# A change to a kernel

A Trainium2 kernel in raw Bass. Each change is traced through the code before it is run; then its result is given, and at the end why.

## The inputs

From the reference program:

~~~python
D_MODEL = 1024
BATCH = 1
SEQ = 256
DEPTH = 2
DA_HEADS = 4
DA_HEAD_DIM = 64
DA_QK_WIDTH = DA_HEADS * 2 * DA_HEAD_DIM
DA_WIDTH = DA_HEADS * 2 * DA_HEAD_DIM
MLA_HEADS = 8
MLA_Q_RANK = 256
MLA_KV_RANK = 128
MLA_NOPE = 64
MLA_ROPE = 32
MLA_V = 64
MLA_QK = MLA_NOPE + MLA_ROPE
MLA_WIDTH = MLA_HEADS * MLA_V
SSM_D_INNER = D_MODEL
SSM_HEAD_DIM = 64
SSM_HEADS = SSM_D_INNER // SSM_HEAD_DIM
SSM_GROUPS = 4
SSM_STATE = 128
SSM_CONV = 4
SSM_CHUNK = 128
SSM_CONV_DIM = SSM_D_INNER + 2 * SSM_GROUPS * SSM_STATE
FFN_DIM = 2816
FFN_CONV = 3
REL_BUCKETS = 32
REL_MAX_DIST = 128
ROPE_THETA = 10000.0
Q_BLOCK = 128
EPS = 1e-6
_IN_SIZES = (DA_QK_WIDTH, DA_QK_WIDTH, DA_WIDTH, MLA_Q_RANK, MLA_KV_RANK, MLA_ROPE,
             SSM_D_INNER, SSM_CONV_DIM, SSM_HEADS, 3 * D_MODEL)
IN_COLS = sum(_IN_SIZES)
_IN_OFFSETS = tuple(int(v) for v in np.cumsum(_IN_SIZES)[:-1])
f32 = jnp.float32
DEPTH_2 = 1
HEAD_DIM = 64
MIX_WIDTH = D_MODEL
A_WIDTH = A_HEADS * HEAD_DIM
def setup_inputs(seed=0):
    out = dict(first_inputs(seed))
    for name, value in second_inputs(seed + 1).items():
        if name != "x":
            out[name + "_2"] = value
    return out
def setup_inputs(seed=0):
    import zlib
    import numpy as np
    out = dict(_drawn_inputs(seed))
    spreads = {}
    factors = {'norm_mix': 3.187,
     'da_q_norm': 8.0,
     'da_k_norm': 5.042,
     'da_subln': 3.604,
     'mla_q_a_norm': 6.997,
     'mla_kv_a_norm': 5.219,
     'mla_q_norm': 5.474,
     'mla_k_norm': 8.0,
     'ssm_conv_b': 3.344,
     'ssm_norm': 2.969,
     'q_norm_g_2': 7.758,
     'k_norm_g_2': 4.533,
     'out_norm_a_g_2': 25.531,
     'out_norm_b_g_2': 25.237,
     'router_group_b_2': 33.344,
     'router_expert_b_2': 51.016,
     'final_norm_g_2': 7.548,
     'norm2_g_2': 8.0}
    for name, (base, spread) in spreads.items():
        noise = np.random.default_rng([zlib.crc32(name.encode()), seed]).standard_normal(out[name].shape)
        drawn = base * np.exp(spread * noise) if base else spread * noise
        out[name] = __import__('jax').numpy.asarray(drawn.astype(out[name].dtype))
    for name, factor in factors.items():
        out[name] = (out[name] * factor).astype(out[name].dtype)
    return out
~~~

## The kernel

This version passes the check below. Parts that the changes do not touch are left out, as marked.

~~~python
from contextlib import ExitStack
import numpy as np
import concourse.bass as bass
from concourse import mybir
F32 = mybir.dt.float32
I32 = mybir.dt.int32
ALU = mybir.AluOpType
ACT = mybir.ActivationFunctionType
AX = mybir.AxisListType.X
P = 128
D = 1024
SEQ = 256
T = SEQ // P
KT = D // P
DEPTH = 2
# ... lines 16 to 25 left out
LAM_INIT = [0.8 - 0.6 * float(np.exp(-0.3 * l)) for l in range(DEPTH)]
# ... lines 27 to 34 left out
EXPERTS = GROUPS * EPG
PAIRS, AT_ONCE = EXPERTS // 2, 2
# ... lines 37 to 55 left out
K_END = K_GRP + 4
K_ROW = K_END
K_END = K_ROW + 4
# ... lines 59 to 64 left out
def packed_inputs(v):
    columns = lambda x: np.asarray(x, np.float32).reshape(-1, P).T
    vectors = np.zeros((P, X_END), np.float32)
    for l in range(DEPTH):
# ... lines 69 to 81 left out
    spread = np.concatenate([np.concatenate([np.asarray(v[name][l], np.float32).reshape(-1) for name in
                                             ("mla_q_norm", "mla_k_norm", "ssm_dt_bias", "ssm_a_log", "ssm_d", "da_lambda")])
                             for l in range(DEPTH)])[None]
# ... lines 85 to 93 left out
def shape_constants():
# ... lines 95 to 124 left out
    count = np.zeros((SEQ, SEQ))
    for window, dil in ((128, 1), (512, 4), (2048, 16)):
        r = window // (2 * dil)
        same = (t[:, None] % dil) == (t[None, :] % dil)
        count += same & (np.abs(t[:, None] // dil - t[None, :] // dil) <= r)
    lnc = np.where(count > 0, np.log(np.maximum(count, 1)), NEG)
# ... lines 131 to 139 left out
assert DEPTH == 2 and ADA_ORDER[-ADA_AHEAD:] == list(range(ADA_AHEAD))
# ... lines 141 to 144 left out
STATIC = PAIRS * PAIR_CHUNKS
# ... lines 146 to 148 left out
UNITS = 6 * DEPTH
CHUNKS = [(l, name) for l in range(DEPTH) for name in LAYER_CHUNKS if l + 1 < DEPTH or name not in [f"ada{i}" for i in range(ADA_AHEAD)]]
# ... lines 151 to 154 left out
X_COLS, X_COLS2, X_C = 0, DEPTH * 384, DEPTH * 384 + W_END
# ... lines 156 to 175 left out
MU = Use(MID_USES, [DEPTH * n for n in LU.per_full], [1 + DEPTH * n for n in LU.per_turn])
# ... lines 177 to 186 left out
def program(nc, a, consts, put_rows, out):
    ctx = ExitStack()
    with ctx:
        def sb(name, shape, dt=F32):
            return ctx.enter_context(nc.sbuf_tensor(name, [P] + shape, dt))[:]
        def sem(name):
            return ctx.enter_context(nc.semaphore(name))
# ... lines 194 to 206 left out
        kc = sb("kc", [K_END])
        ones = sb("ones", [P])
# ... lines 209 to 212 left out
        cols, cols2 = shaped(vectors[:, X_COLS:X_COLS2], DEPTH, 384), vectors[:, X_COLS2:X_C]
        rows = sb("rows", [DEPTH, R_END])
# ... lines 215 to 237 left out
        S = view(0, 1024)
# ... lines 239 to 353 left out
        acc = [ctx.enter_context(nc.psum_tensor(f"acc{b}", [P, 1024], F32))[:] for b in range(2)]
        aux = ctx.enter_context(nc.psum_tensor("aux", [P, 1024], F32))[:]
        aux2 = ctx.enter_context(nc.psum_tensor("aux2", [P, 512], F32))[:]
        pmod = ctx.enter_context(nc.psum_tensor("pmod", [P, 512], F32))[:]
        three_banks = [aux[:, 0:512], aux[:, 512:1024], aux2]
        ident = kc[:, K_ID:K_ID + P]
        tri = kc[:, K_TRI:K_TRI + P]
# ... lines 361 to 365 left out
        ada_done = sem("ada_done")
# ... lines 367 to 403 left out
        tok_t, tok_out, x_last, fin_ready, stored = (sem(n) for n in ("tok_t", "tok_out", "x_last", "fin_ready", "stored"))
# ... lines 405 to 447 left out
        def _(sp):
            sp.dma_start(xT, a["x_features"]).then_inc(x_in, 16)
            sp.dma_start(kc, consts[:, 0:K_END]).then_inc(kc_in, 16)
# ... lines 451 to 484 left out
            sp.wait_ge(*release_of(DEPTH - 1, "bc1"))
# ... lines 486 to 490 left out
            sp.wait_ge(*release_of(DEPTH - 1, "ada11"))
# ... lines 492 to 498 left out
                w, c0, c1 = {"m_qa": ("w_in_2", 0, 512), "m_kva": ("w_in_2", 512, 768), "m_qb": ("w_in_2", 768, 1280),
                             "m_kb": ("w_in_2", 1280, 1792), "m_vb": ("w_in_2", 1792, 2304),
                             "m_wo0": ("w_out_2", 0, 512), "m_wo1": ("w_out_2", 512, 1024)}[name]
                sp.dma_start(shaped(ring[:, s, 0:KT * (c1 - c0)], KT, c1 - c0),
                             a[w].rearrange("l (k p) n -> p (l k) n", p=P)[:, :, c0:c1]).then_inc(landed[s], 16)
                if name == "m_kb":
                    expert_load(0)
            mid_done("m_kb", 2)
            expert_load(1)
            mid_done("m_vb", 2)
            expert_load(2)
            sp.wait_ge(t2_out, 6)
            expert_load(3)
            sp.wait_ge(oT_out, 2)
            expert_load(4)
            expert_load(5)
            mid_done("m_wo0", 4)
            expert_load(6)
            mid_done("m_wo1", 4)
            expert_load(7)
            for n in range(W_SLOTS, STATIC):
                sp.wait_ge(spent, n - W_SLOTS + 1)
                expert_load(n)
            sp.wait_ge(routed, 1)
            trips = sp.value_load(meta[0:1, 0:1], min_val=1, max_val=OVER)
            with sp.Fori(0, trips) as i:
                expert = sp.value_load(meta[0:1, bass.ds(i + 1, 1)], min_val=0, max_val=EXPERTS - 1)
                for c in range(LOOP_CHUNKS):
                    sp.wait_ge(spent, i * LOOP_STEP + (STATIC + c - W_SLOTS + 1))
                    s = (STATIC + c) % W_SLOTS
                    sp.dma_start(slots8[s], expert_source(expert, c)).then_inc(expert_in[s], 16)
            for half in range(2):
                sp.wait_ge(fin_ready, half + 1)
                sp.dma_start(out[0, 0:P, 512 * half:512 * half + 512], fin[:, 0, 512 * half:512 * half + 512]).then_inc(stored, 16)
            sp.wait_ge(stored, 16 * 4)
        @block.tensor
        def _(pe):
            def transposes(ins_outs, signal):
                for src, dst in ins_outs:
                    n = src.shape[0]
# ... lines 539 to 544 stand in the diff
                        pe.wait_ge(x_sq, 2 * before + k // 2 + 1)
                    mm = pe.matmul(aux2[:, 0:SEQ], ones, squared[:, k, :], start=(k == 0), stop=(k == KT - 1))
                mm.then_inc(x_ss, 1)
            norm_sum(0)
            early = acc[0][:, 0:512]
            def bias_group(g):
                pe.wait_ge(step_ready, 2 * g + 2)
                if g >= 2:
                    pe.wait_ge(bias_out, g - 1)
                for j in range(4):
                    mm = pe.matmul(acc[1][32 * j:32 * j + 32, 512 * (g % 2):512 * (g % 2) + 512], tab.rearrange("p h g -> p (h g)"),
                                   steps[(2 * g + j // 2) % STEP_BUFFERS][:, 512 * (j % 2):512 * (j % 2) + 512], start=True, stop=True)
                    if j % 2:
                        mm.then_inc(bias_full, 1)
            pe.wait_ge(c_ready, 1)
            for i in range(ADA_AHEAD):
                pe.wait_ge(landed[i], 16)
                for k in range(2):
                    for j in range(4):
                        mm = pe.matmul(early[32 * j:32 * j + 32, :], cwide[:, 2 * i + k, :], ring[:, i, 2048 * k + 512 * j:2048 * k + 512 * j + 512],
                                       start=(i == 0 and k == 0), stop=(i == 3 and k == 1))
                mm.then_inc(*((part_ready, 3), (dn_done, 5), (part_ready, 1), (dn_done, 1))[i])
                if i == 3:
                    pe.drain().then_inc(early_full, 1)
                for g in GROUPS_OF_LOAD[i]:
                    bias_group(g)
            pe.wait_ge(kc_in, 16)
            pe.wait_ge(early_out, 1)
# ... lines 573 to 578 stand in the diff
                    pe.wait_ge(landed[s], value)
                    return ring[:, s, :]
                def open_acc(use):
                    b = LU.buf[use]
                    pe.wait_ge(acc_free[b], l * LU.per_turn[b] + LU.turn[use])
                def feature_piece(use, j, w, c0, x, fresh=None):
                    n = w.shape[1]
                    for k in range(n):
                        if fresh is not None:
                            pe.wait_ge(h_ready, fresh + k + 1)
                        mm = pe.matmul(acc[LU.buf[use]][:, SEQ * j:SEQ * j + SEQ], w[:, k, c0:c0 + P], x[:, k, :],
                                       start=(k == 0), stop=(k == n - 1))
                    mm.then_inc(acc_full[LU.buf[use]], 1)
                def token_piece(use, t, at, w, x, signal=True, fresh=None):
                    n, width = w.shape[1], w.shape[2]
                    for k in range(n):
                        if fresh is not None:
                            pe.wait_ge(h_ready, fresh + k + 1)
                        mm = pe.matmul(acc[LU.buf[use]][:, at:at + width], x[:, k, P * t:P * t + P], w[:, k, :],
                                       start=(k == 0), stop=(k == n - 1))
                    if signal:
                        mm.then_inc(acc_full[LU.buf[use]], 1)
                def token_chunk(name, width=512, fresh=None):
                    w = shaped(arrived(name)[:, 0:KT * width], KT, width)
                    open_acc(name)
                    for t in range(T):
                        token_piece(name, t, 512 * t, w, hT, fresh=fresh if t == 0 else None)
                def gate_pieces(name, first, last, fresh=None):
                    w = shaped(arrived(name), KT, 512)
                    if first == 0:
                        open_acc(name)
                    for j in range(first, last):
                        feature_piece(name, j, w, P * j, hT, fresh=fresh if j == 0 else None)
                token_chunk("q", fresh=2 * KT * l)
                token_chunk("k")
                token_chunk("v")
                token_chunk("ml", ML_W + SM_H)
                pe.wait_ge(qk_n, l + 1)
# ... lines 617 to 629 stand in the diff
                for t in range(T):
                    open_acc(f"uq{t}")
                    token_piece(f"uq{t}", t, 0, wq[:, :, 0:512], cT, signal=False)
                    token_piece(f"uq{t}", t, 512, wq[:, :, 512:768], cT)
                for t in range(T):
                    open_acc(f"ukv{t}")
                    token_piece(f"ukv{t}", t, 0, wkv[:, :, 0:512], cT[:, 2:3, :], signal=False)
                    token_piece(f"ukv{t}", t, 512, wkv[:, :, 512:1024], cT[:, 2:3, :])
                pe.wait_ge(dt_ready, l + 1)
                for t in range(T):
                    mm = pe.matmul(pmod[:, 48 + SM_H * t:48 + SM_H * (t + 1)], tri, da[:, t, :], start=True, stop=True)
                mm.then_inc(cs_full, 1)
                def da_unit(n):
                    return [(0, 0, 4, 1), (1, 0, 2, 2), (1, 2, 2, 2)][n]
                def ml_unit(n):
                    return [(0, 0, 8, 1), (1, 0, 4, 2), (1, 4, 4, 2)][n]
                def da_scores(n):
                    t, h0, nh, nk = da_unit(n)
                    for i in range(nh):
                        for m in range(2):
                            mm = pe.matmul(aux[:, 512 * m + P * nk * i:512 * m + P * nk * (i + 1)],
                                           qTa[64 * m:64 * m + 64, h0 + i, P * t:P * t + P],
                                           kTa[64 * m:64 * m + 64, h0 + i, 0:P * nk], start=True, stop=True)
                    mm.then_inc(s_full, 1)
                def ml_scores(n):
                    t, h0, nh, nk = ml_unit(n)
                    for i in range(nh):
                        mm = pe.matmul(aux[:, P * nk * i:P * nk * (i + 1)], qTm[0:ML_QK, h0 + i, P * t:P * t + P],
                                       kTm[0:ML_QK, h0 + i, 0:P * nk], start=True, stop=True)
                    mm.then_inc(s_full, 1)
                def prob_transposes(count):
                    transposes([(S[:, P * i:P * i + P], aux[:, P * i:P * i + P]) for i in range(count)], t_full)
                def values(n, unit, width, v):
                    t, h0, nh, nk = unit
                    pe.wait_ge(t_out, l * 6 + n + 1)
                    if n:
                        pe.wait_ge(o_out, l * 6 + n)
                    for i in range(nh):
                        for k in range(nk):
                            mm = pe.matmul(aux2[:, width * i:width * i + width], PT[:, i * nk + k, :], v(h0 + i, k),
# ... lines 670 to 723 left out
                transposes([(xb[:, 8 + g, 0:P], aux2[:, P * g:P * g + P]) for g in range(SM_G)], bm_t)
# ... lines 725 to 728 left out
                def cb(t):
                    for g in range(SM_G):
                        mm = pe.matmul(aux2[:, P * g:P * g + P], xb[:, 8 + g, P * t:P * t + P],
                                       xb[:, 12 + g, P * t:P * t + P], start=True, stop=True)
                    mm.then_inc(cb_full, 1)
                def decays(hc):
                    pe.wait_ge(csm_ready, 4 * l + hc + 1)
                    for g in range(2):
                        pe.matmul(aux[:, 512 * g:512 * g + 512], ones[64 * g:64 * g + 64, :],
                                  csm[64 * g:64 * g + 64].rearrange("p h n -> p (h n)"), start=True, stop=True).then_inc(r_full, 1)
                def diagonal(hc):
# ... lines 740 to 745 left out
                    for h in range(8):
                        mm = pe.matmul(aux2[:, SM_D * h:SM_D * h + SM_D], E[:, h, :],
# ... lines 748 to 750 left out
                for hc in range(4):
                    mm = pe.matmul(pmod[:, P * hc:P * hc + P], dasel[:, hc, :], tri, start=True, stop=True)
# ... lines 753 to 773 left out
                gate_pieces("gc0", 2, 4)
                diagonal(2)
                decays(3)
                gate_pieces("gc1", 0, 2)
                pe.wait_ge(seg_ready, 4 * l + 4)
                for g in range(SM_G):
                    mm = pe.matmul(aux[:, SEQ * g:SEQ * g + SEQ], xb[:, 12 + g, P:2 * P], stT[:, SEQ * g:SEQ * g + SEQ],
                                   start=True, stop=True)
                mm.then_inc(yo_full, 1)
                diagonal(3)
                gate_pieces("gc1", 2, 3)
                pe.wait_ge(y_n, 3 * l + 1)
                pe.wait_ge(yo_out, 2 * l + 2)
                transposes([(y[:, 0, P * k:P * k + P], aux[:, P * k:P * k + P]) for k in range(KT)], ysT_t)
                pe.wait_ge(y_n, 3 * l + 2)
                pe.wait_ge(y_out, 4 * l + 4)
                transposes([(y[:, 1, P * k:P * k + P], aux2[:, P * k:P * k + P]) for k in range(4)], ysT_t)
                gate_pieces("gc1", 3, 4)
                pe.wait_ge(y_n, 3 * l + 3)
                pe.wait_ge(ysT_out, 2 * l + 1)
                transposes([(y[:, 1, P * k:P * k + P], aux[:, P * (k - 4):P * (k - 4) + P]) for k in range(4, 8)], ysT_t)
                pe.wait_ge(ysT_out, 2 * l + 2)
                pe.wait_ge(ysT_late, 2 * l + 2)
                for i in range(2):
                    w = shaped(arrived(f"bc{i}"), KT, 512)
                    open_acc(f"bc{i}")
                    for j in range(4):
                        feature_piece(f"bc{i}", j, w, P * j, ysT)
                w = shaped(arrived("wo0"), KT, 512)
                open_acc("wo0")
                for half in range(2):
                    pe.wait_ge(merged, 2 * l + half + 1)
                    for j in range(4):
                        for k in range(4 * half, 4 * half + 4):
                            mm = pe.matmul(acc[LU.buf["wo0"]][:, SEQ * j:SEQ * j + SEQ], w[:, k, P * j:P * j + P], gates[:, 0, k, :],
                                           start=(k == 0 and j % 2 == 0), stop=(k == KT - 1), skip_group_check=True)
                        if half:
                            mm.then_inc(acc_full[LU.buf["wo0"]], 1)
                w = shaped(arrived("wo1"), KT, 512)
                open_acc("wo1")
# ... lines 814 to 819 stand in the diff
                pe.wait_ge(act_ready, 11 * l + 10)
                for i in range(6):
                    k0, k1 = 4 * i, min(4 * i + 4, FT)
                    w = shaped(arrived(f"dn{i}")[:, 0:D * (k1 - k0)], k1 - k0, D)
                    if i == 5:
                        pe.wait_ge(act_ready, 11 * l + 11)
                    order = [(k, f) for k in range(k0, k1) for f in range(KT)] if i < 5 else [(k, f) for f in range(KT) for k in range(k0, k1)]
                    for k, f in order:
                        dst = (acc[LU.buf["dn0"]], aux)[f // 4][:, SEQ * (f % 4):SEQ * (f % 4) + SEQ]
                        mm = pe.matmul(dst, w[:, k - k0, P * f:P * f + P], act[:, k, :],
                                       start=(k == 0 and f % 2 == 0), stop=(k == FT - 1), skip_group_check=True)
                        if k == FT - 1 and f % 2 and f < KT - 1:
# ... lines 832 to 837 stand in the diff
                return ring[:, s, :]
            def mid_token_chunk(name, width, between=None):
                w = shaped(mid_arrived(name)[:, 0:KT * width], KT, width)
                b = MU.buf[name]
                pe.wait_ge(acc_free[b], MU.turn[name])
                for t in range(T):
                    for k in range(KT):
                        if name == MID_CHUNKS[0] and t == 0:
                            wait_tile(1, k)
                        mm = pe.matmul(acc[b][:, 512 * t:512 * t + width], hT[:, k, P * t:P * t + P], w[:, k, :],
                                       start=(k == 0), stop=(k == KT - 1))
                    mm.then_inc(acc_full[b], 1)
                    if between and t == 0:
                        between()
            def sum_squares(n):
                norm_sum(4 * DEPTH + 2 * (n - 1), (sqx, sqx2)[n - 1])
            def wait_tile(n, k):
                pe.wait_ge(h_ready, 2 * KT * DEPTH + KT * (n - 1) + k + 1)
            mid_token_chunk("m_qa", 512)
            mid_token_chunk("m_kva", 256)
            mid_token_chunk("m_qb", 512)
            mid_token_chunk("m_kb", 512)
            pe.wait_ge(a2_n, 1)
            transposes([(qa2[:, t, P * j:P * j + P], aux[:, SEQ * j + P * t:SEQ * j + P * t + P])
                        for j in range(4) for t in range(T)], t2)
            def keys_transposes():
                pe.wait_ge(t2_out, 1)
                transposes([(kd2[:, t, g].rearrange("p a d -> p (a d)"), aux[:, SEQ * g + P * t:SEQ * g + P * t + P])
                            for g in range(2) for t in range(T)], t2)
            mid_token_chunk("m_vb", 512, keys_transposes)
            def scores(u):
                t, first, b = u // 2 % 2, 2 * (u % 2), 1 - u % 2
                for i in range(2):
                    for m in range(2):
                        q, k = (qTa2, kTa2[64 * m:64 * m + 64, u % 2, :]) if u < 4 else (qTb2, kTb2[64 * m:64 * m + 64, first + i, :])
                        mm = pe.matmul(acc[b][:, 512 * m + SEQ * i:512 * m + SEQ * i + SEQ],
                                       q[64 * m:64 * m + 64, first + i, P * t:P * t + P], k, start=True, stop=True)
                mm.then_inc(s_full, 1)
            def linear_transposes(n):
                if n:
                    pe.wait_ge(t2_out, 2 + n)
                else:
                    pe.wait_ge(b2_n, 1)
                j0, src = 2 * (n % 2), (qb2, kb2)[n // 2]
                transposes([(src[:, t, P * (j0 + j):P * (j0 + j) + P], pmod[:, SEQ * j + P * t:SEQ * j + P * t + P])
                            for j in range(2) for t in range(T)], t2)
            def outputs_transposes(n):
                pe.wait_ge(on_n, n + 1)
                transposes([(o2[n][:, t, P * j:P * j + P], (aux, acc[0])[n][:, SEQ * j + P * t:SEQ * j + P * t + P])
                            for j in range(4) for t in range(T)], oT_t)
            pe.wait_ge(t2_out, 2)
            pe.wait_ge(acc_free[1], MU.turn["m_kb"] + 1)
            scores(0)
            linear_transposes(0)
# ... lines 892 to 897 stand in the diff
                for m in range(2):
                    transposes([(S2[u % 2][:, P * i:P * i + P], aux[:, P * i:P * i + P]) for i in range(4 * m, 4 * m + 4)], t_full)
                if u < 3:
                    linear_transposes(u + 1)
                if u < 6:
                    if u in (2, 3):
                        pe.wait_ge(t2_out, u + 3)
                    scores(u + 2)
                if u:
                    pe.wait_ge(o_out, UNITS + u)
                for m in range(2):
                    pe.wait_ge(t_out, UNITS + 2 * u + m + 1)
                    for i in range(2):
                        head = 4 * (u % 2) + 2 * i + m
                        for k in range(T):
                            v = va2[:, k, D2 * (head // 4):D2 * (head // 4 + 1)] if u < 4 else vb2[:, k, D2 * head:D2 * head + D2]
# ... lines 914 to 919 stand in the diff
            for half in range(2):
                pe.wait_ge(oT_out, half + 1)
                for j in range(4):
                    for k in range(4 * half, 4 * half + 4):
                        mm = pe.matmul(acc[b][:, SEQ * j:SEQ * j + SEQ], w[:, k, P * j:P * j + P], hT[:, k, :],
                                       start=(k == 0 and j % 2 == 0), stop=(k == KT - 1), skip_group_check=True)
                    if half:
                        mm.then_inc(acc_full[b], 1)
            w, b = shaped(mid_arrived("m_wo1"), KT, 512), MU.buf["m_wo1"]
            for j in range(4):
                for k in range(KT):
                    mm = pe.matmul(acc[b][:, SEQ * j:SEQ * j + SEQ], w[:, k, P * j:P * j + P], hT[:, k, :],
                                   start=(k == 0), stop=(k == KT - 1))
                mm.then_inc(acc_full[b], 1)
            sum_squares(2)
# ... lines 935 to 940 stand in the diff
                        wait_tile(2, k)
                    mm = pe.matmul(pmod[:, 128 + 36 * t:128 + 36 * (t + 1)], hT[:, k, P * t:P * t + P], rwt[:, k, :],
                                   start=(k == 0), stop=(k == KT - 1))
# ... lines 944 to 951 stand in the diff
            pe.matmul(pmod[:, 288:320], ones, sel[:, 0, :], start=False, stop=True)
            pe.matmul(pmod[:, 320:352], ones, sel[:, 0, :], start=True, stop=False)
            pe.matmul(pmod[:, 320:352], ones, sel[:, 1, :], start=False, stop=True).then_inc(pos_full, 1)
            pe.wait_ge(h2_out, T)
            def gather(bank, b, k0=0, k1=KT):
                for k in range(k0, k1):
                    for t in range(T):
                        mm = pe.matmul(acc[bank][:, P * k:P * k + P], h2t[:, t, P * k:P * k + P],
                                       pm[:, b, t].rearrange("p e c -> p (e c)"), start=(t == 0), stop=(t == T - 1))
                if k1 == KT:
                    mm.then_inc(gx_full, 1)
                    transposes([(pw[:, b, t].rearrange("p e c -> p (e c)"), pmod[:, 256 + P * t:256 + P * t + P]) for t in range(T)], pt_full)
            def hidden(c0, b, dst):
                for e in range(AT_ONCE):
                    static_in(c0 + e)
                for k in range(KT):
                    for e in range(AT_ONCE):
                        w = shaped(slots8[(c0 + e) % W_SLOTS], KT, DE)
                        mm = pe.matmul(dst[CAP * e:CAP * e + CAP, :], xg[:, b, k, CAP * e:CAP * e + CAP], w[:, k, :],
                                       start=(k == 0), stop=(k == KT - 1))
                        if k == KT - 1:
                            mm.then_inc(spent, 1)
            def hidden_parts(n, dst):
                w = shaped(slots8[n % W_SLOTS], KT, DE)
                for k in range(KT):
                    at = ROWS * (k % PARTS)
                    mm = pe.matmul(dst[at:at + ROWS, :], xg[:, 0, k, at:at + ROWS], w[:, k, :],
                                   start=(k < PARTS), stop=(k >= KT - PARTS))
                    if k >= KT - PARTS:
                        mm.then_inc(part_full, 1)
                pe.drain().then_inc(spent, 1)
            def down_parts(n):
                w = shaped(slots8[n % W_SLOTS], 4, D)
                for n_ in range(2):
                    for k in range(PARTS):
                        at = ROWS * k
                        mm = pe.matmul(aux[at:at + ROWS, 512 * n_:512 * n_ + 512], heT[:, k, at:at + ROWS],
                                       w[:, k, 512 * n_:512 * n_ + 512], start=True, stop=True)
                        if n_:
                            mm.then_inc(part_full, 1)
                pe.drain().then_inc(spent, LOOP_STEP - 2)
            def turn():
                transposes([(he[:, P * j:P * j + P], aux2[:, P * j:P * j + P]) for j in range(4)], he_t)
            def down(c0):
                for e in range(AT_ONCE):
                    static_in(c0 + e)
                for k in range(4):
                    for n in range(2):
                        for e in range(AT_ONCE):
                            w = shaped(slots8[(c0 + e) % W_SLOTS], 4, D)
                            mm = pe.matmul(aux[CAP * e:CAP * e + CAP, 512 * n:512 * n + 512], heT[:, k, CAP * e:CAP * e + CAP],
                                           w[:, k, 512 * n:512 * n + 512], start=(k == 0), stop=(k == 3))
                            if k == 3 and n == 1:
                                mm.then_inc(spent, 1)
            def scatter(bank, b):
                for t in range(T):
                    for n in range(2):
                        mm = pe.matmul((acc[bank], aux)[t][:, 512 * n:512 * n + 512], pmT[:, b, P * t:P * t + P], ygs[:, 512 * n:512 * n + 512],
                                       start=True, stop=True)
# ... lines 1011 to 1018 stand in the diff
                b, c0 = q % 2, PAIR_CHUNKS * q
                pe.wait_ge(gx_out, q + 1)
                hidden(c0, b, acc[b][:, 0:512])
                if q:
                    pe.wait_ge(yg_out, q)
                    pe.wait_ge(pt_out, q)
                    pe.wait_ge(he_ready, q)
                    scatter(1 - b, 1 - b)
                hidden(c0 + AT_ONCE, b, acc[b][:, 512:1024])
                if q < PAIRS - 1:
                    pe.wait_ge(pm_ready, q + 2)
# ... lines 1030 to 1035 stand in the diff
                    pe.wait_ge(pt_out, q + 1)
                    gather(1 - b, 1 - b, SPLIT, KT)
                pe.wait_ge(he_out, q + 1)
                if q:
                    pe.wait_ge(x_added, 2 * q)
                down(c0 + 2 * AT_ONCE)
            pe.wait_ge(yg_out, PAIRS)
            pe.wait_ge(pt_out, PAIRS)
            scatter(0, 1)
            pe.wait_ge(routed, 1)
            trips = pe.value_load(meta[0:1, 0:1], min_val=1, max_val=OVER)
            with pe.Fori(0, trips) as i:
                def loop_in(n):
                    s = n % W_SLOTS
                    pe.wait_ge(expert_in[s], i * 16 + (EXPERT_BASE[s] + 16 * (n // W_SLOTS + 1)))
                pe.wait_ge(pm_ready, i + (PAIRS + 1))
                pe.wait_ge(he_ready, i + PAIRS)
                gather(1, 0)
                pe.wait_ge(gx_out, i + (PAIRS + 1))
                pe.wait_ge(x_added, i * 2 + 2 * PAIRS)
                loop_in(STATIC)
                hidden_parts(STATIC, acc[0][:, 0:512])
                loop_in(STATIC + 1)
                hidden_parts(STATIC + 1, acc[0][:, 512:1024])
                for m, part in enumerate((hs, he)):
                    pe.wait_ge(part_out, i * 2 + (m + 1))
                    pe.matmul(acc[1][:, 512 * m:512 * m + 512], fold, part, start=True, stop=True).then_inc(fold_full, 1)
                pe.wait_ge(he_ready, i + (PAIRS + 1))
                turn()
                pe.wait_ge(he_out, i + (PAIRS + 1))
                loop_in(STATIC + 2)
                down_parts(STATIC + 2)
                pe.wait_ge(yg_out, i + (PAIRS + 1))
                pe.wait_ge(pt_out, i + (PAIRS + 1))
                scatter(0, 0)
        @block.scalar
        def _(act_):
            act = act_
            copy = lambda dst, src: act.activation(dst, src, ACT.Copy)
            act.dma_start(places, a["places"]).then_inc(places_in, 16)
            act.dma_start(vectors, a["vectors"]).then_inc(vectors_in, 16)
# ... lines 1077 to 1087 left out
            act.dma_start(rows.rearrange("p l n -> p (l n)"), a["spread"].to_broadcast([P, DEPTH * R_END])).then_inc(rows_in, 16)
            act.wait_ge(x_ss, 1)
            root(rstd, aux2[:, 0:SEQ], D, (x_rt, 1))
            for g in range(STEP_GROUPS):
                act.wait_ge(bias_full, 2 * g + 2)
                copy(bias1[:, g, :] if g < 4 else bias0[:, g - 4, :], acc[1][:, 512 * (g % 2):512 * (g % 2) + 512]).then_inc(bias_out, 1)
            act.drain().then_inc(acc_free[1], 1)
            for l in range(DEPTH):
                cc, rc = cols[:, l, :], rows[:, l, :]
                def full(use, piece):
                    b = LU.buf[use]
                    act.wait_ge(acc_full[b], l * LU.per_full[b] + LU.full[use] + piece + 1)
                    return acc[b]
# ... lines 1101 to 1117 left out
                def take_transposes(n, count):
                    act.wait_ge(t_full, l * 6 + n + 1)
                    copy(PT[:, 0:count, :], shaped(aux[:, 0:P * count], count, P)).then_inc(t_out, 1)
                def norm_root():
                    squares(4 * l + 2)
                    act.wait_ge(x_ss, 2 * l + 2)
                    root(rstd, aux2[:, 0:SEQ], D, (x_rt, 1))
# ... lines 1125 to 1192 left out
                for n, filler in enumerate(("ga0", "ga1", "gb0")):
# ... lines 1194 to 1203 left out
                    for i in range(nh):
                        act.activation(junk[:, 512 * (n % 2) + P * i:512 * (n % 2) + P * (i + 1)], aux2[:, P * i:P * i + P], ACT.Square, accum_out=sso[:, t, h0 + i:h0 + i + 1])
                    copy(o[:, t, P * h0:P * (h0 + nh)], aux2[:, 0:P * nh]).then_inc(o_out, 1)
# ... lines 1207 to 1244 left out
                copy(bmt, aux2).then_inc(bm_out, 1)
# ... lines 1246 to 1258 left out
                def take_ysT(turn):
                    act.wait_ge(ysT_t, 3 * l + turn)
                    t = turn > 1
                    for k in range(4):
                        last = act.activation(ysT[:, k, P * t:P * t + P], (aux, aux2)[t][:, P * k:P * k + P], ACT.Copy, scale=cc[:, V_SN + k:V_SN + k + 1])
# ... lines 1264 to 1295 left out
                root(rstd, aux2[:, 0:SEQ], D, (x_rt, 1))
            def square_x(n):
                squares(4 * DEPTH + 2 * (n - 1), (sqx, sqx2)[n - 1])
            def root_x(n):
                act.wait_ge(x_ss, 2 * DEPTH + n)
                root(rstd, aux2[:, 0:SEQ], D, (x_rt, 1))
            def mid_full(name, piece):
                act.wait_ge(acc_full[MU.buf[name]], MU.full[name] + piece + 1)
                return acc[MU.buf[name]]
# ... lines 1305 to 1334 left out
            for u in range(8):
                act.wait_ge(s_max, UNITS + u + 1)
                for i in range(4):
                    s = S2[u % 2][:, SEQ * i:SEQ * i + SEQ]
                    last = act.activation(s, acc[1 - u % 2][:, SEQ * i:SEQ * i + SEQ] if u < 4 else s, ACT.Exp,
# ... lines 1340 to 1351 left out
            act.wait_ge(h_ready, 2 * KT * DEPTH + 2 * KT)
            act.wait_ge(tok_t, T)
            for t in range(T):
                copy(x_tok[:, t, :], acc[1 - t]).then_inc(tok_out, 1)
# ... lines 1356 to 1362 left out
            def take_gathered(b, bank, n):
                act.wait_ge(gx_full, n)
                copy(xg[:, b], shaped(acc[bank], KT, P)).then_inc(gx_out, 1)
                act.wait_ge(pt_full, n)
                copy(pmT[:, b], pmod[:, 256:256 + SEQ]).then_inc(pt_out, 1)
            def silu(b, whole):
                act.wait_ge(spent, whole)
                act.activation(hs, acc[b][:, 0:DE], ACT.Silu).then_inc(g_silu, 1)
            def turn_back(n):
                act.wait_ge(he_t, n)
                copy(heT, shaped(aux2, 4, P)).then_inc(he_out, 1)
# ... lines 1374 to 1377 left out
            for q in range(PAIRS):
                silu(q % 2, PAIR_CHUNKS * q + AT_ONCE)
                turn_back(q + 1)
                if q < PAIRS - 1:
# ... lines 1382 to 1385 left out
            with act.Fori(0, trips) as i:
                take_gathered(0, 1, i + (PAIRS + 1))
                for m, part in enumerate((hs, he)):
                    act.wait_ge(part_full, i * (3 * PARTS) + PARTS * (m + 1))
                    copy(part, acc[0][:, 512 * m:512 * m + 512]).then_inc(part_out, 1)
                act.wait_ge(fold_full, i * 2 + 1)
                act.activation(hs, acc[1][:, 0:DE], ACT.Silu).then_inc(g_silu, 1)
                turn_back(i + (PAIRS + 1))
# ... lines 1394 to 1405 left out
        def _(pool):
            pool.memset(ones, 1.0)
# ... lines 1408 to 1412 left out
        def _(dve):
            D_ = dve.drain
            tt, ts, stt = dve.tensor_tensor, dve.tensor_scalar, dve.scalar_tensor_tensor
            def positions():
# ... lines 1417 to 1421 left out
                ts(posthr, posthr, kc[:, K_THC:K_THC + 1], None, ALU.add)
                tt(tab[:, 0:DA_H, :], bc(rtab, 2, 4), bc(kc[:, K_GRP:K_GRP + 4], 1, DA_H), ALU.mult)
                D_()
            def angles():
                for t in range(T):
                    ts(ang[:, t, :], kc[:, K_INV:K_INV + 16], poscf[:, t:t + 1], None, ALU.mult)
# ... lines 1428 to 1434 left out
                for _ in range(2):
# ... lines 1436 to 1487 left out
            for l in range(DEPTH):
                cc, rc = cols[:, l, :], rows[:, l, :]
                def full(use, piece):
                    b = LU.buf[use]
                    dve.wait_ge(acc_full[b], l * LU.per_full[b] + LU.full[use] + piece + 1)
                    return acc[b]
# ... lines 1494 to 1512 left out
                def mix_gains():
                    if l == 0:
                        dve.wait_ge(ada_done, 1)
                    tt(mod[:, 0:16], (modr if l else pmod)[:, 0:16], cc[:, V_ADA:V_ADA + 16], ALU.add)
# ... lines 1517 to 1519 left out
                if l == 0:
                    dve.wait_ge(early_full, 1)
                    dve.tensor_copy(first_sums, acc[0][:, 0:512]).then_inc(early_out, 1)
# ... lines 1523 to 1530 left out
                tt(subw, cc[:, V_SUB:V_SUB + 1], kc[:, K_LAM + DEPTH + l:K_LAM + DEPTH + l + 1], ALU.mult)
# ... lines 1532 to 1546 left out
                tt(lamv[:, 7:8], lamv[:, 6:7], kc[:, K_LAM + l:K_LAM + l + 1], ALU.subtract)
# ... lines 1548 to 1555 left out
                if l == 0:
                    dve.wait_ge(bias_in, 16 * 2)
                    tt(biasm, biasm, bc(kc[:, K_CM:K_CM + 384], 1, DA_H), ALU.add)
# ... lines 1559 to 1581 left out
                dve.tensor_copy(csb, shaped(pmod[:, 48:80], T, SM_H)).then_inc(cs_out, 1)
# ... lines 1583 to 1638 left out
                for n in range(3):
# ... lines 1640 to 1642 left out
                    mask = kc[:, K_CM + (P if t else 0):K_CM + (P if t else 0) + K]
# ... lines 1644 to 1646 left out
                    if n < 2:
                        for u in range(T):
                            dve.wait_ge(z_tanh, 4 * l + 2 * n + u + 1)
                            part = zb[:, u, 512 * n:512 * n + 512]
                            last = stt(part, part, 1.0, acc[LU.buf[f"z{n}"]][:, 512 * u:512 * u + 512], ALU.add, ALU.mult)
# ... lines 1652 to 1660 left out
                    tt(shaped(o[:, t, ML_V * h0:ML_V * (h0 + nh)], nh, ML_V), shaped(aux2[:, 0:ML_V * nh], nh, ML_V),
                       bc(rps[:, 0:nh], 2, ML_V), ALU.mult).then_inc(o_out, 1)
                for c in range(4):
                    dve.wait_ge(tap0, 16 * l + 4 * c + 4)
                    for k in (2, 1, 0):
                        d = 3 - k
                        for j in range(4):
                            f = 4 * c + j
                            last = stt(xb[:, f, d:], acc[LU.buf[f"xbc{c}"]][:, SEQ * j:SEQ * j + SEQ - d], swh[:, 16 * k + f:16 * k + f + 1],
# ... lines 1670 to 1685 left out
                def spread_sums(hc):
                    if hc == 0:
                        dve.wait_ge(csT_full, l + 1)
                    tt(csm, bc(pmod[:, P * hc:P * hc + P], 1, 4), bc(kc[:, K_ROW:K_ROW + 4], 2, P), ALU.mult).then_inc(csm_ready, 1)
                def take_cb(t):
                    dve.wait_ge(cb_full, 2 * l + t + 1)
                    tt(cbm, shaped(aux2, SM_G, P), bc(tri, 1, SM_G), ALU.mult).then_inc(cb_out, 1)
# ... lines 1693 to 1721 left out
                for hc in range(4):
# ... lines 1723 to 1751 left out
                    tt(half_y, half_y, aux2, ALU.add).then_inc(y_out, 1)
# ... lines 1753 to 1788 left out
                for i in range(11):
                    dve.wait_ge(u_tap, 44 * l + 4 * i + 4)
                    for k in (1, 0):
                        d = 2 - k
                        for j in range(4):
                            f = (0, FT)[j // 2] + 2 * i + j % 2
                            last = stt(u4[:, i % 2, j, d:], acc[LU.buf[f"up{i}"]][:, SEQ * j:SEQ * j + SEQ - d],
# ... lines 1796 to 1802 left out
                if l + 1 < DEPTH:
                    for i in range(ADA_AHEAD):
                        ada(i)
                for f in range(0, KT, 2):
# ... lines 1807 to 1810 left out
                    add_to_x((acc[LU.buf["dn0"]], aux)[f // 4], f % 4, f, mod[:, 40:48])
                    if f == 2:
                        D_().then_inc(*free("dn0"))
            def norm_x(n, gain):
                dve.wait_ge(x_rt, 2 * DEPTH + n)
# ... lines 1816 to 1836 left out
            def rope2(x, heads, cos, sin):
                v = x.rearrange("p t (h s d) -> p t h s d", s=2, d=32)
                c, s = (bc(shaped(kc[:, at:at + 64], T, 32), 2, heads) for at in (cos, sin))
# ... lines 1840 to 1851 left out
            def take_output(u):
# ... lines 1853 to 1856 left out
                tt(dst, shaped(aux2[:, 0:256], 2, 2, D2), bc(r, 3, D2), ALU.mult).then_inc(o_out, 1)
# ... lines 1858 to 1864 left out
            def output_T(n):
                dve.wait_ge(oT_t, n + 1)
                gain = cols2[:, (W_OA, W_OB)[n]:(W_OA, W_OB)[n] + 4]
                tt(hT[:, 4 * n:4 * n + 4, :], shaped((aux, acc[0])[n], 4, SEQ), bc(gain, 2, SEQ), ALU.mult).then_inc(oT_out, 1)
            def take_linear(n):
                dve.wait_ge(t2, 3 + n)
                j0, dst = 2 * (n % 2), (qTb2, kTb2)[n // 2]
                dve.tensor_copy(dst[:, j0:j0 + 2, :], shaped(pmod, 2, SEQ)).then_inc(t2_out, 1)
            def largest(u):
                b, t = u % 2, u // 2 % 2
                dve.wait_ge(s_full, UNITS + u + 1)
                src = shaped(acc[1 - b], 4, SEQ)
                if u >= 4:
                    dst = shaped(S2[b], 4, SEQ)
                    tt(dst, src, bc(kc[:, K_LNC + SEQ * t:K_LNC + SEQ * (t + 1)], 1, 4), ALU.add)
# ... lines 1880 to 1902 left out
            for i in range(2):
                name = f"m_wo{i}"
                for j in (0, 2):
                    dve.wait_ge(acc_full[MU.buf[name]], MU.full[name] + j + 2)
                    part = xT[:, 4 * i + j:4 * i + j + 2, :].rearrange("p k n -> p (k n)")
                    tt(part, part, acc[MU.buf[name]][:, SEQ * j:SEQ * j + 2 * SEQ], ALU.add).then_inc(x_new, 1)
            norm_x(2, cols2[:, W_N2:W_END])
            def first_of(dst, x, best, n):
# ... lines 1911 to 1914 left out
                tt(ev[:, :, 0:n], dst, bc(kc[:, K_TIE:K_TIE + n], 1, T), ALU.mult)
# ... lines 1916 to 1921 left out
            tt(lg, shaped(pmod[:, 128:200], T, 36), bc(rb2, 1, T), ALU.add)
# ... lines 1923 to 1959 left out
            tt(psl, shaped(pmod[:, 256:320], T, EXPERTS), sel, ALU.mult)
            dve.tensor_copy(cnt, pmod[:, 320:352])
# ... lines 1962 to 1964 left out
            def match_slots(b, slot_of, gate_of):
                tt(pm[:, b], bc(bc(kc[:, K_IOTA:K_IOTA + CAP], 1, AT_ONCE), 1, T), bc(slot_of, 3, CAP), ALU.is_equal)
# ... lines 1967 to 1970 left out
            def overflow_table():
                row = lambda n: kc[:, K_IOTA:K_IOTA + n]
# ... lines 1973 to 2001 left out
            def times_up(b, up_full, n):
                dve.wait_ge(*up_full)
                dve.wait_ge(g_silu, n)
                tt(shaped(he, 4, P), hs.rearrange("p (m k) -> p k m", k=4), acc[b][:, DE:2 * DE].rearrange("p (m k) -> p k m", k=4),
                   ALU.mult).then_inc(he_ready, 1)
            def add_scattered(bank, n, signal):
                for t in range(T):
                    dve.wait_ge(sc_full, n * 2 - 1 + t)
                    tt(x_tok[:, t, :], x_tok[:, t, :], (acc[bank], aux)[t], ALU.add).then_inc(signal, 1)
# ... lines 2011 to 2013 left out
            for q in range(PAIRS):
# ... lines 2015 to 2017 left out
                if q + 2 < PAIRS:
                    dve.wait_ge(pt_full, q + 1)
                    match_pair(q + 2)
            dve.wait_ge(pt_full, PAIRS)
            trips = dve.value_load(meta[0:1, 0:1], min_val=1, max_val=OVER)
            with dve.Fori(0, trips) as i:
# ... lines 2024 to 2027 left out
                dve.wait_ge(pt_full, i + PAIRS)
                whole = lambda x: x[:, 0].rearrange("p t e c -> p t (e c)")
                for c in range(PARTS):
                    tt(whole(pm)[:, :, ROWS * c:ROWS * c + ROWS], bc(kc[:, K_IOTA:K_IOTA + ROWS], 1, T), pslr.to_broadcast([P, T, ROWS]), ALU.is_equal)
                D_()
                tt(whole(pw), whole(pm), gq.to_broadcast([P, T, P]), ALU.mult).then_inc(pm_ready, 1)
                add_scattered(0, i + PAIRS, x_added)
                times_up(1, (fold_full, i * 2 + 2), i + (PAIRS + 1))
            add_scattered(0, trips + PAIRS, x_last)
            for t in range(T):
                dve.wait_ge(x_rt, 2 * DEPTH + 2 + t + 1)
# ... lines 2039 to 2067 left out
~~~

## The check

Each version is built for the chip and then run in the instruction-level simulator with its race detector on. The run must end, and the outputs must be finite and agree with the reference within bounds. A version can fail by a data race, a semaphore race, a deadlock, NaN or inf, wrong values, a read of memory that it has not written, or a refusal by the build. The simulator fills memory that was never written with NaN and refuses most reads of bytes that still belong to an earlier tile.

## Change 1, to the kernel above

~~~diff
--- before.py
+++ after.py
@@ -539,6 +539,9 @@
                     last = pe.transpose(dst, src, ident[0:n, 0:n])
                 last.then_inc(signal, 1)
             pe.wait_ge(fill, 1)
+            def keep_busy(count, scratch=pmod[:, 256:512]):
+                for _ in range(count):
+                    pe.matmul(scratch, ones, kc[:, 0:256], start=True, stop=True)
             def norm_sum(before, squared=sqx):
                 for k in range(KT):
                     if k % 2 == 0:
@@ -573,6 +576,7 @@
             for j in range(4):
                 mm = pe.matmul(pmod[:, j:16:4], first_sums[:, P * j:P * j + P], ident[:, 0:P:32], start=True, stop=True)
             mm.then_inc(ada_done, 1)
+            keep_busy(8, acc[0][:, 0:256])
             for l in range(DEPTH):
                 def arrived(name):
                     s, value = LAYER_RING[l, name]
@@ -617,13 +621,16 @@
                 for n in range(4):
                     i, h0 = n // 2, 2 * (n % 2)
                     if n == 3:
+                        keep_busy(2)
                         pe.wait_ge(qkT_out, 4 * l + 1)
                     transposes([(qk[:, i, t, P * (h0 + h):P * (h0 + h) + P], three_banks[n % 3][:, SEQ * h + P * t:SEQ * h + P * t + P])
                                 for h in range(2) for t in range(T)], qkT)
+                keep_busy(2)
                 pe.wait_ge(c_n, l + 1)
                 pe.wait_ge(qkT_out, 4 * l + 4)
                 transposes([(ml[:, t, P * j:P * j + P], aux[:, SEQ * j + P * t:SEQ * j + P * t + P])
                             for j in range(3) for t in range(T)], cT_t)
+                keep_busy(2)
                 pe.wait_ge(cT_out, l + 1)
                 w = arrived("uqkv")
                 wq, wkv = shaped(w[:, 0:1536], 2, 768), shaped(w[:, 1536:2560], 1, 1024)
@@ -814,6 +821,7 @@
                 for j in range(4):
                     feature_piece("wo1", j, w, P * j, gates[:, 0])
                 norm_sum(4 * l + 2)
+                keep_busy(7, aux[:, 0:256])
                 for i in range(11):
                     gate_pieces(f"up{i}", 0, 4, fresh=2 * KT * l + KT if i == 0 else None)
                 open_acc("dn0")
@@ -832,6 +840,7 @@
                             mm.then_inc(dn_pair, 1)
                     mm.then_inc(dn_done, 1)
                 norm_sum(4 * l + 4)
+                keep_busy(7 if l < DEPTH - 1 else 6, aux[:, 0:256])
             def mid_arrived(name):
                 s, value = MID_RING["mid", name]
                 pe.wait_ge(landed[s], value)
@@ -892,6 +901,8 @@
             pe.wait_ge(acc_free[0], MU.turn["m_vb"] + 1)
             scores(1)
             for u in range(8):
+                if u >= 6:
+                    keep_busy(1)
                 pe.wait_ge(p_exp, UNITS + u + 1)
                 if u:
                     pe.wait_ge(t_out, UNITS + 2 * u)
@@ -914,6 +925,7 @@
                             mm = pe.matmul(aux2[:, D2 * (2 * i + m):D2 * (2 * i + m + 1)], PT2[u % 2][:, 2 * (2 * m + i) + k, :], v,
                                            start=(k == 0), stop=(k == T - 1))
                 mm.then_inc(o_full, 1)
+            keep_busy(3)
             outputs_transposes(0)
             outputs_transposes(1)
             w, b = shaped(mid_arrived("m_wo0"), KT, 512), MU.buf["m_wo0"]
@@ -935,6 +947,7 @@
             for t in range(T):
                 transposes([(xT[:, k, P * t:P * t + P], acc[1 - t][:, P * k:P * k + P]) for k in range(KT)], tok_t)
             pe.wait_ge(late_in, 16 * 8)
+            keep_busy(2)
             for t in range(T):
                 for k in range(KT):
                     if t == 0:
@@ -944,8 +957,10 @@
             mm.then_inc(lg_full, 1)
             for t in range(T):
                 if t:
+                    keep_busy(2, aux2[:, 0:256])
                     pe.wait_ge(h2_out, t)
                 transposes([(hT[:, k, P * t:P * t + P], aux[:, P * k:P * k + P]) for k in range(KT)], h2_t)
+            keep_busy(1, aux2[:, 0:256])
             pe.wait_ge(og_ready, 1)
             pe.matmul(pmod[:, 256:288], tri, sel[:, 0, :], start=True, stop=True)
             pe.matmul(pmod[:, 288:320], tri, sel[:, 1, :], start=True, stop=False)
@@ -1011,8 +1026,9 @@
                     mm.then_inc(sc_full, 1)
             def static_in(n):
                 pe.wait_ge(expert_in[n % W_SLOTS], EXPERT_BASE[n % W_SLOTS] + 16 * (n // W_SLOTS + 1))
+            pe.wait_ge(tok_out, T)
+            keep_busy(6, aux2[:, 0:256])
             pe.wait_ge(pm_ready, 1)
-            pe.wait_ge(tok_out, T)
             gather(0, 0)
             SPLIT = 5
             for q in range(PAIRS):
@@ -1030,6 +1046,8 @@
                     if q:
                         pe.wait_ge(x_added, 2 * q)
                     gather(1 - b, 1 - b, 0, SPLIT)
+                if q == PAIRS - 1:
+                    keep_busy(2, aux2[:, 0:256])
                 pe.wait_ge(he_ready, q + 1)
                 turn()
                 if q < PAIRS - 1:
~~~

### Trace

**Step 1. The hunks in order.**
- H1 defines `keep_busy(count, scratch=pmod[:, 256:512])`, which issues `pe.matmul(scratch, ones, kc[:, 0:256], start=True, stop=True)` with no semaphore.
- H2: 8 matmuls into `acc[0][:, 0:256]` after `ada_done`.
- H3: 2 + 2 + 2 into `pmod[:, 256:512]` around the q/k and latent transposes, in both layers.
- H4: 7 into `aux[:, 0:256]` after `norm_sum(4 * l + 2)`.
- H5: 7 or 6 into `aux[:, 0:256]` after `norm_sum(4 * l + 4)`.
- H6: 1 each at u = 6 and 7 into `pmod`. H7: 3 into `pmod` after the attention loop.
- H8: 2 into `pmod` after `late_in`. H9: 2 into `aux2[:, 0:256]` at t = 1, and 1 more before `og_ready`.
- H10: `tok_out` wait moved ahead of `pm_ready`, with 6 into `aux2` between. H11: 2 into `aux2` at q = PAIRS - 1.

**Step 2. Operands.** The output is 128 x 256 fp32, 1 KiB per partition. The banks are: `acc[0]` two, `acc[1]` two, `aux` two, `aux2` one, `pmod` one, eight in all. Each scratch slice therefore lies inside one bank. `ones` and `kc` are SBUF fp32 with 128 partitions, legal for TensorE. `kc` is wider than 256, since it holds 512 columns at K_LNC alone. `ones` comes from the pool memset, and `pe.wait_ge(fill, 1)` stands before the helper. `kc` comes from one DMA, and `pe.wait_ge(kc_in, 16)` precedes the first call in H2. Sums of 128 constants stay finite unless NEG is enormous. The NEG line and the column layout are left out, and nobody reads the scratch as a result.

**Step 3. What can go wrong.** With no semaphore, counts cannot shift. Two dangers of the fillers are checked here. One is another engine reading the same bank, since the Trainium skill's PSUM page makes any two engines on one bank and quadrant a collision, disjoint columns included. The other is `start=True` clearing has_written bits in a bank with an open group.

**Step 4. H2.** Does DVE still read `acc[0]`? Its read is `tensor_copy(first_sums, acc[0][:, 0:512]).then_inc(early_out, 1)`, and PE passed `pe.wait_ge(early_out, 1)`. The early group ended before that. DVE next reads `pmod[:, 0:16]`, another bank. ACT's bias copies read `acc[1]`. Chunk "q" writes `acc[0]` later on PE, opening with start=True. Nothing collides.

**Step 5. H3, layer 0.** DVE reads `pmod[:, 0:16]` in `mix_gains`. Could that overlap the n == 3 calls? `token_chunk("q", fresh=0)` waits `h_ready` 1 to 8, and the modulated features need `mod`, which that read produces. `pe.wait_ge(qk_n, l + 1)` comes later still. Only 16 columns are written into `pmod` early, and later modulation comes from `modr`. The cumulative sums into `pmod[:, 48:80]` are issued after all three H3 calls, so `csb`'s reader comes after them too. Lines 1523-1546 are only partly printed, and no printed line there reads `pmod`.

**Step 6. H3, layer 1.** The last `pmod` readers of layer 0 are `spread_sums(0..3)`, whose reads carry `csm_ready`. `decays(3)` waits `csm_ready` 4l + 4 = 4, so all four reads finished well before layer 1. The `csb` copy is earlier in DVE's strict FIFO. Closed by `decays`.

**Step 7. H4.** `aux` last held transposed `y`. Turn 1 fills all 1024 columns; ACT takes k 0..3 and the rest is signalled by `ysT_late`. Turn 3 writes `aux[:, 0:512]`. Before "bc0", PE waits `ysT_out` 2l + 2 and `ysT_late` 2l + 2. The printed count matches two turns on each side, although the DVE lines are left out. Moreover `bc` needs all of `ysT`, so the readers of those banks are behind it. `norm_sum` and `root` use `aux2`, a separate bank. The next group in `aux` opens at k = 0, f = 4 with `start=True`, which clears the bits; f = 5 then finds its columns clear and overwrites. The dummy bits do no harm.

**Step 8. H5, the sharpest place.** `aux[:, 0:512]` holds down-projection pieces f = 4, 5, read by DVE's `add_to_x(... aux ...)` at f = 4; f = 6 reads the other bank. Are those reads finished? `norm_sum(4l+4)` waits `x_sq` at 2(4l+4) + 1..4: 9..12 for l = 0, 17..20 for l = 1. At k = 4 the third wait demands squares of x tiles 4 and 5, which need x after that very add. The dummy matmuls come after the whole `norm_sum`, with k = 6's wait passed as well. In layer 1 the squares have base 4 * DEPTH = 8, the same number. The body of `squares` is left out, but its input is the updated `xT`. All groups in `aux` stopped at k = FT - 1. ACT's `root` reads `aux2`.

**Step 9. H6 and H7.** `pmod` carries `linear_transposes(0..3)`; `take_linear` raises `t2_out` to 3..6. At u = 3 PE waits `t2_out` u + 3 = 6, the last. At u = 6 no reader remains, and `largest`, the exponentials and `take_output` use `acc`, `S2` and `aux2`. H7 has the same state.

**Step 10. H8.** No use of `pmod` lies between H7 and here. The logits groups at columns 128:200 start after the dummies, so no open group loses its bits.

**Step 11. H9.** DVE is now reading `pmod` logits under `lg_full`; the scratch was switched to `aux2`, so no shared bank. Who reads `aux2`? `root_x(2)` did, and `norm_x(2)` waits `x_rt` before producing the `h_ready` tiles that PE has awaited through `wait_tile(2, 7)`. `take_output(7)` precedes that through the output chain. ACT's h2 copies concern `aux`. The call before `og_ready` meets the same facts.

**Step 12. H10.** Can the moved wait deadlock? ACT copies `x_tok` (raising `tok_out`) before the omitted lines that follow, and needs `tok_t` and `h_ready`, both already supplied. PE needs nothing from `pm_ready` for it. The swap only changes which finished condition is met first, and both still precede `gather(0, 0)`. `aux2` has no use since H9.

**Step 13. H11.** `aux2` was last filled by `turn()` for q = PAIRS - 2 and read by `turn_back` with `he_out`. PE waited `he_out` (q + 1) = PAIRS - 1 in that trip, before `down`. The dummy is followed by `turn()` on the same queue, and matmuls complete in order, so the real transposes land last. `hidden` for this trip wrote `acc[b]`, not `aux2`.

**Step 14. Weighing.** Every scratch bank is quiet and has no open group. The riskiest access is H5, writing `aux` just after DVE consumed it; the `x_sq` waits inside `norm_sum(4 * l + 4)` close it. Residual risk sits in unseen `pmod` or `aux` readers. The forecast is a pass.

Verdict before the run: it passes the check (chance of passing: 90 in 100).

### Result

The version passed the check. It also gave the right result on a Trainium2 chip.

## Why change 1 passed

A near version failed with a data race:

~~~text
PsumBankConflict: PSUM bank conflict (core 0): DVE READ(pmod) and the earlier PE WRITE(pmod) both use PSUM bank 7, partitions 0-31, and nothing orders them: the earlier instruction is PE instruction #76 and engine DVE is only synchronized with PE instructions through #68.
Prior Instruction I-653 :  PE Matmult out=[dt.float32@pmod_set+256:[[512, 128], [1, 256]]] in=[dt.float32@kc_set:[[1605, 128], [1, 256]], dt.float32@ones_set:[[128, 128], [1, 128]]] start_tensor_calc=True stop_tensor_calc=True tile_size=(128, 128) tile_position=(0, 0) 
[cut]
~~~

From that version to this one:

~~~diff
--- before.py
+++ after.py
@@ -577,5 +577,5 @@
                 mm = pe.matmul(pmod[:, j:16:4], first_sums[:, P * j:P * j + P], ident[:, 0:P:32], start=True, stop=True)
             mm.then_inc(ada_done, 1)
-            keep_busy(8)
+            keep_busy(8, acc[0][:, 0:256])
             for l in range(DEPTH):
                 def arrived(name):
@@ -822,5 +822,5 @@
                     feature_piece("wo1", j, w, P * j, gates[:, 0])
                 norm_sum(4 * l + 2)
-                keep_busy(7)
+                keep_busy(7, aux[:, 0:256])
                 for i in range(11):
                     gate_pieces(f"up{i}", 0, 4, fresh=2 * KT * l + KT if i == 0 else None)
@@ -841,5 +841,5 @@
                     mm.then_inc(dn_done, 1)
                 norm_sum(4 * l + 4)
-                keep_busy(7 if l < DEPTH - 1 else 6)
+                keep_busy(7 if l < DEPTH - 1 else 6, aux[:, 0:256])
             def mid_arrived(name):
                 s, value = MID_RING["mid", name]
@@ -958,8 +958,8 @@
             for t in range(T):
                 if t:
-                    keep_busy(2)
+                    keep_busy(2, aux2[:, 0:256])
                     pe.wait_ge(h2_out, t)
                 transposes([(hT[:, k, P * t:P * t + P], aux[:, P * k:P * k + P]) for k in range(KT)], h2_t)
-            keep_busy(1)
+            keep_busy(1, aux2[:, 0:256])
             pe.wait_ge(og_ready, 1)
             pe.matmul(pmod[:, 256:288], tri, sel[:, 0, :], start=True, stop=True)
@@ -1028,5 +1028,5 @@
                 pe.wait_ge(expert_in[n % W_SLOTS], EXPERT_BASE[n % W_SLOTS] + 16 * (n // W_SLOTS + 1))
             pe.wait_ge(tok_out, T)
-            keep_busy(6, acc[0][:, 0:256])
+            keep_busy(6, aux2[:, 0:256])
             pe.wait_ge(pm_ready, 1)
             gather(0, 0)
@@ -1048,5 +1048,5 @@
                     gather(1 - b, 1 - b, 0, SPLIT)
                 if q == PAIRS - 1:
-                    keep_busy(2, acc[1 - b][:, 0:256])
+                    keep_busy(2, aux2[:, 0:256])
                 pe.wait_ge(he_ready, q + 1)
                 turn()
~~~

The easiest place to break was right after `mm.then_inc(ada_done, 1)`. That increment frees DVE to read `(modr if l else pmod)[:, 0:16]` in `mix_gains`, while TensorE goes straight on to the dummy matmuls, which signal nothing.

The line that keeps it right is `keep_busy(8, acc[0][:, 0:256])`. DVE's copy from `acc[0]` finished before TensorE passed `pe.wait_ge(early_out, 1)`.

The near version had `keep_busy(8)`, writing `pmod[:, 256:512]`. Its message gives a TensorE write at `pmod_set+256`, 256 columns wide, as PE instruction #76, with DVE synchronized only through #68. The gap of 8 equals the eight dummies after the signalling matmul. The printed part of the message, which is cut, does not show the DVE instruction, so the read in `mix_gains` is the likely one. Columns 0:16 and 256:512 are disjoint, but the rule, stated by the Trainium skill's PSUM page and enforced by the message, goes by bank and 32-partition quadrant.

The later `pmod` calls in layer 0 are safe because `token_chunk("q", fresh=2 * KT * l)` first waits for `h_ready` 1 to 8, features that need `mod`.

The trace in hindsight. Steps 3 to 5 decided it: the bank rule, the `early_out` wait for `acc[0]`, and the `h_ready` waits before `pmod` is used again. Recounts hold: eight banks in all, `x_sq` 9..12 and 17..20, `t2_out` 3..6, `he_out` PAIRS - 1. Step 4 did not spell out that DVE's `pmod` read is unordered with these eight dummies; the near version shows it.

Step 2 rested on the unprinted increment of `fill`, step 5 on unprinted DVE lines around `mix_gains`, step 7 on those raising `ysT_late`, step 8 on the body of `squares`. The pass settles these for the checker, and the correct chip result agrees.

To carry over. When unsignalled filler matmuls are added after a signalling matmul, list every VectorE or ScalarE read or write of PSUM that the signal releases, and check that the scratch lies in another PSUM bank or 32-partition quadrant, or that something, such as a wait on that engine, orders the access before the fillers; disjoint columns of one bank and quadrant do not help.
